# A change to a kernel

A Trainium2 kernel in raw Bass. Each change is traced through the code before it is run; then its result is given, and at the end why.

## The inputs

From the reference program:

~~~python
D_MODEL = 1024
BATCH = 1
SEQ = 256
DEPTH = 2
D_MIX = D_MODEL
N_MIXERS = 4
GROUP_W = D_MIX // N_MIXERS
MLA_HEADS = 4
MLA_V = GROUP_W // MLA_HEADS
MLA_NOPE = MLA_V
MLA_ROPE = MLA_NOPE // 2
MLA_Q_RANK = D_MODEL // 4
MLA_KV_RANK = D_MODEL // 8
ROPE_THETA = 10000.0
MAX_START = 4096
CONV_CH = GROUP_W
CONV_K = 3
GMLP_GROUPS = 4
GMLP_CHUNK = 128
NSA_HEADS = 4
NSA_DH = GROUP_W // NSA_HEADS
CMP_LEN = 32
CMP_STRIDE = 16
CMP_HIDDEN = 4 * NSA_DH
SEL_LEN = 64
N_SELECT = 16
WINDOW = 512
Q_BLOCK = 128
FORCE_SCORE = 1e4
D_FF = 7 * D_MODEL // 2
N_EXPERTS = 8
TOP_K = 2
EPS = 1e-6
NEG = -1e30
IN_SIZES = (MLA_Q_RANK, MLA_KV_RANK, MLA_ROPE,
            CONV_CH, CONV_CH, CONV_CH,
            GROUP_W, GROUP_W,
            NSA_HEADS * NSA_DH,
            NSA_DH, NSA_DH, NSA_DH, NSA_DH, NSA_DH, NSA_DH,
            NSA_HEADS * 3)
D_IN = sum(IN_SIZES)
kernel_name = 'hybrid_mla_conv_gmlp_nsa_moe'
~~~

The reference program's inputs, by name, type and shape:

~~~text
x: float32 [1, 256, 1024]
positions: int32 [1, 256]
attn_norm: float32 [2, 1024]
w_in: float32 [2, 1024, 2348]
mla_q_norm: float32 [2, 256]
mla_w_uq: float32 [2, 256, 384]
mla_kv_norm: float32 [2, 128]
mla_w_ukv: float32 [2, 128, 512]
conv_w: float32 [2, 3, 256]
gmlp_ln: float32 [2, 256]
gmlp_w_s: float32 [2, 4, 128, 128]
gmlp_b_s: float32 [2, 4, 128]
nsa_pe_k: float32 [2, 32, 64]
nsa_w1_k: float32 [2, 2048, 256]
nsa_w2_k: float32 [2, 256, 64]
nsa_pe_v: float32 [2, 32, 64]
nsa_w1_v: float32 [2, 2048, 256]
nsa_w2_v: float32 [2, 256, 64]
group_norm: float32 [2, 4, 256]
w_o: float32 [2, 1024, 1024]
ffn_norm: float32 [2, 1024]
dense_w_gate: float32 [1, 1024, 3584]
dense_w_up: float32 [1, 1024, 3584]
dense_w_down: float32 [1, 3584, 1024]
moe_router: float32 [1, 1024, 8]
moe_w_gate: float32 [1, 8, 1024, 3584]
moe_w_up: float32 [1, 8, 1024, 3584]
moe_w_down: float32 [1, 8, 3584, 1024]
final_norm: float32 [1024]
~~~

## The kernel

This version passes the check below. Parts that the changes do not touch are left out, as marked.

~~~python
from contextlib import ExitStack
import concourse.bass as bass
from concourse import mybir
ALU = mybir.AluOpType
ACT = mybir.ActivationFunctionType
F32 = mybir.dt.float32
F32R = mybir.dt.float32r
I32 = mybir.dt.int32
AX_X = mybir.AxisListType.X
P = 128
EPS = 1e-6
NEG = -1e30
HUGE = 3.0e38
NOPE, ROPE, HEADS = 64, 32, 4
QK = NOPE + ROPE
HALF = ROPE // 2
DH = 64
CMP_STRIDE, CMP_LEN = 16, 32
TWO_PI_HI = 6.28125
TWO_PI_LO = 0.0019353071795864769
ROUND_MAGIC = 12582912.0
PI_SAFE = 3.1415925
W = 512
RING = 3
PARTS = 3
def hybrid_trunk(nc, x, positions, rope_inv, attn_norm, w_in, mla_q_norm, mla_w_uq, mla_kv_norm, mla_w_ukv,
# ... lines 27 to 29 left out
    _, SEQ, D = x.shape
    L = attn_norm.shape[0]
    NB = SEQ // P
    KT = D // P
    D_IN = w_in.shape[2]
# ... lines 35 to 37 left out
    GW = D // 4
    QR, KVR = mla_q_norm.shape[1], mla_kv_norm.shape[1]
    NC = SEQ // CMP_STRIDE - CMP_LEN // CMP_STRIDE + 1
    CH = nsa_w1_k.shape[2]
# ... lines 42 to 44 left out
    (CQ, CKV, KR, CB, CC, CHV, GU, GV, NQ, NKC, NVC, NKS, NVS, NKW, NVW, NGL, END) = at
    assert END == D_IN
    IN_CHUNKS = [(c, min(W, D_IN - c)) for c in range(0, D_IN, W)]
    NIN = len(IN_CHUNKS)
    MIX = NIN + 4
    assert MIX % RING == 0
    ORDER = [(0, 0, 0), (0, 0, 1), (1, 0, 0), (1, 0, 1)]
# ... lines 52 to 60 left out
    row_at, rows = {}, 0
    for name, n in (("attn", L * KT), ("ffn", L * KT), ("q", L * QR // P), ("kv", L * KVR // P),
                    ("group", L * KT), ("bs", L * 4), ("pe_k", L * 16), ("pe_v", L * 16)):
        row_at[name] = rows
        rows += n
    assert rows <= P
    with ExitStack() as ctx:
        def sb(name, shape, dt=F32):
            return ctx.enter_context(nc.sbuf_tensor(name, shape, dt))
        def sem(name):
            return ctx.enter_context(nc.semaphore(name))
        bank = [ctx.enter_context(nc.psum_tensor(f"bank{i}", [P, W], F32)) for i in range(8)]
# ... lines 73 to 77 left out
        vrows = sb("vrows", [P, P])
        cols = sb("cols", [P, P])
        ident = sb("ident", [P, P])
# ... lines 81 to 83 left out
        shift = sb("shift", [P, 2, P])
        carry = sb("carry", [P, 2, P])
# ... lines 86 to 90 left out
        pos_i = sb("pos_i", [P, NB], I32)
        pos_f = sb("pos_f", [P, NB])
        inv = sb("inv", [P, HALF])
        ang = sb("ang", [P, NB, HALF])
        turns = sb("turns", [P, NB, HALF])
        sin_t = sb("sin_t", [P, NB, HALF])
        cos_t = sb("cos_t", [P, NB, HALF])
        ln_row = sb("ln_row", [P, L, GW])
        cw_row = sb("cw_row", [P, L, 3 * GW])
        fin_row = sb("fin_row", [P, D])
        w_uq = sb("w_uq", [P, L, QR // P, HEADS * QK])
        w_ukv = sb("w_ukv", [P, L, HEADS * 2 * DH])
        w2 = sb("w2", [P, L, 2, CH // P, DH])
        ws_raw = y[:, 0, :].rearrange("p (g j) -> p g j", g=L * 4)
        wsT = sb("wsT", [P, L * 4, P])
        w_r = sb("w_r", [P, KT, E])
        bn = sb("bn", [P, NB, 6])
        mv = sb("mv", [P, NB, 2])
        hidT = sb("hidT", [P, 2, CH // P, 16])
        hidR = sb("hidR", [P, CH // P, HEADS, 32])
# ... lines 111 to 122 left out
        ms = sb("ms", [P, 16])
        rs = sb("rs", [P, 16])
# ... lines 125 to 134 left out
        cnt = sb("cnt", [P, 2])
# ... lines 136 to 149 left out
        proj = tsb("proj", [P, NB, D_IN])
        junk = tsb("junk", [P, D])
        gel = tsb("gel", [P, NB, 2 * GW])
        conv_u = tsb("conv_u", [P, NB, GW])
        conv_k = tsb("conv_k", [P, 3, NB, GW])
        cn = tsb("cn", [P, NB, QR + KVR])
        cT = tsb("cT", [P, 3, SEQ])
        q5 = tsb("q5", [P, NB, HEADS + 1, QK])
        kk = tsb("kk", [P, NB, HEADS, QK])
        vv = tsb("vv", [P, NB, HEADS, DH])
        rt = tsb("rt", [P, 4, NB, HEADS + 1, HALF])
        qT = tsb("qT", [P, HEADS, SEQ])
        kT = tsb("kT", [P, HEADS, SEQ])
        nqT = tsb("nqT", [P, HEADS, SEQ])
        nkT = tsb("nkT", [P, 2, SEQ])
# ... lines 165 to 179 left out
        loaded = [sem(f"ring_loaded{i}") for i in range(RING)]
        landed = [sem(f"piece_landed{i}") for i in range(2 * RING)]
        s_hi = sem("high_part_ready")
        s_lo = sem("low_part_ready")
# ... lines 184 to 191 stand in the diff
        s_cols = sem("columns_ready")
        s_wsp = sem("ws_turned")
        s_wsc = sem("ws_copied")
        s_ws = sem("ws_masked")
        s_ang = sem("angles_ready")
        s_sin = sem("sines_ready")
# ... lines 198 to 206 left out
        s_pp = sem("projection_in_psum")
        s_pea = sem("projection_out_by_scalar")
        s_pev = sem("projection_out_by_vector")
        s_h = sem("residual_ready")
        s_gel = sem("gelu_ready")
        s_gex = sem("gate_exp_ready")
        s_cms = sem("latent_mean_square")
        s_crs = sem("latent_scale")
        s_cn = sem("latent_scaled")
        s_cp = sem("latent_turned")
        s_cT = sem("latent_ready")
        s_qp = sem("q_and_kv_in_psum")
        s_qa = sem("q_and_kv_out")
        s_rope = sem("rope_done")
        s_qTp = sem("mla_qk_turned")
        s_qT = sem("mla_qk_ready")
        s_nTp = sem("nsa_qk_turned")
        s_nT = sem("nsa_qk_ready")
# ... lines 225 to 227 left out
        s_hg = sem("compress_hidden_ready")
        s_hr = sem("compress_hidden_repeated")
# ... lines 230 to 233 left out
        s_pc = sem("compressed_probs")
        s_pcp = sem("compressed_probs_turned")
        s_pcT = sem("compressed_probs_ready")
# ... lines 237 to 242 stand in the diff
        s_sv = sem("gmlp_mixed")
        s_sp = sem("scores_in_psum")
        s_mx = sem("row_max_ready")
# ... lines 246 to 274 left out
        def columns(name, i):
            c = row_at[name] + i
            return cols[:, c:c + 1]
        def ring_ready(eng, q):
            eng.wait_ge(loaded[q % RING], 16 * (q // RING + 1))
        def piece_ready(eng, f, j):
            eng.wait_ge(landed[j % (2 * RING)], f * (16 * PIECES // (2 * RING)) + 16 * (j // (2 * RING) + 1))
# ... lines 282 to 286 left out
        def split_schedule(split, silu, product, turned_out, others):
            for j in range(PIECES + 1):
                if j - PARTS >= 0:
                    part, n, hh = ORDER[j - PARTS]
# ... lines 291 to 301 left out
        YE_AT = 2
        SCATTER_AFTER = 1
        ADD_AT = 4
# ... lines 305 to 322 stand in the diff
        small(ws_raw[:, :, :], gmlp_w_s.rearrange("l g i j -> i (l g) j"))
        for l in range(L):
            small(ln_row[:, l, :], gmlp_ln[l:l + 1, :].to_broadcast([P, GW]))
            small(cw_row[:, l, :], conv_w[l:l + 1].rearrange("l k c -> l (k c)").to_broadcast([P, 3 * GW]))
            small(w_uq[:, l, :, :], mla_w_uq[l].rearrange("(k p) n -> p k n", p=P))
# ... lines 328 to 332 left out
        SMALL = 16 * len(small_loads)
# ... lines 334 to 338 left out
        def _(sp):
# ... lines 340 to 346 left out
            def load(q, dst, src):
                l, j = divmod(q, MIX)
                if j >= RING:
                    sp.wait_ge(*reader(q - RING))
                elif l:
                    sp.wait_ge(s_hi, PIECES - 2 * RING + 2 * (j + 1))
                    sp.wait_ge(s_lo, PIECES - 2 * RING + 2 * (j + 1))
                sp.dma_start(dst, src).then_inc(loaded[q % RING], 16)
            def tiled(q):
# ... lines 356 to 362 stand in the diff
                    load(q, wtile[q % RING].rearrange("p (k n) -> p k n", k=16),
                         w1[l].rearrange("(k p) n -> p k n", p=P))
                    q += 1
# ... lines 366 to 368 left out
            def load_ffn(f, l, wg, wu, wd):
                for j, (part, n, hh) in enumerate(ORDER):
                    if j < 2 * RING:
                        sp.wait_ge(*reader(MIX * (l + 1) - RING + j // 2))
                    past(sp, s_hi, f * PIECES + (j - 2 * RING + 1))
                    past(sp, s_lo, f * PIECES + (j - 2 * RING + 1))
                    if part < 2:
                        src = (wg, wu)[part][hh * D // 2:(hh + 1) * D // 2, n * W:(n + 1) * W]
                        k = KT // 2
                    else:
                        src = wd[n * W + hh * W // 2:n * W + (hh + 1) * W // 2, :]
                        k = 2
                    sp.dma_start(piece_in[j % (2 * RING)].rearrange("p (k n) -> p k n", k=k),
                                 src.rearrange("(k p) n -> p k n", p=P)).then_inc(landed[j % (2 * RING)], 16)
# ... lines 383 to 390 left out
            sp.wait_ge(s_over, 1)
# ... lines 392 to 396 left out
            sp.wait_ge(s_y, 2 * L + 1)
            for b in range(NB):
                sp.dma_start(out[0, b * P:(b + 1) * P, :], xs[:, b, :]).then_inc(s_out, 16)
            sp.wait_ge(s_out, 16 * NB)
        @block.gpsimd
        def _(pool):
            pc_n = [0]
            def link(ins):
# ... lines 405 to 413 stand in the diff
            pool.wait_ge(s_zero, 1)
            link(pool.iota(iota_i[:, :], [[1, P]], base=0, channel_multiplier=0))
            link(pool.affine_select(out=ident[:, :], in_=ident[:, :], compare_op=ALU.not_equal, fill=1.0,
                                    base=0, pattern=[[-1, P]], channel_multiplier=1))
            link(pool.affine_select(out=amask[:, :], in_=amask[:, :], compare_op=ALU.is_ge, fill=NEG,
                                    base=0, pattern=[[-1, P]], channel_multiplier=1))
            link(pool.affine_select(out=tri[:, :], in_=tri[:, :], compare_op=ALU.is_gt, fill=0.0,
                                    base=0, pattern=[[1, P]], channel_multiplier=-1))
            for s in (1, 2):
                link(pool.affine_select(out=shift[:, s - 1, :], in_=shift[:, s - 1, :], compare_op=ALU.not_equal,
                                        fill=1.0, base=s, pattern=[[-1, P]], channel_multiplier=1))
                link(pool.affine_select(out=carry[:, s - 1, :], in_=carry[:, s - 1, :], compare_op=ALU.not_equal,
                                        fill=1.0, base=s - P, pattern=[[-1, P]], channel_multiplier=1))
            for b in range(NB):
                link(pool.affine_select(out=cmask[:, b, :], in_=cmask[:, b, :], compare_op=ALU.is_ge, fill=NEG,
                                        base=b * P - (CMP_LEN - 1), pattern=[[-CMP_STRIDE, 16]],
                                        channel_multiplier=1))
                link(pool.affine_select(out=cvalid[:, b:b + 1], in_=cvalid[:, b:b + 1], compare_op=ALU.is_ge,
                                        fill=0.0, base=b * P - (CMP_LEN - 1), pattern=[[0, 1]],
                                        channel_multiplier=1))
            pool.tensor_copy(iota_s[:, :], iota_i[:, :]).then_inc(s_const, 1)
# ... lines 435 to 448 stand in the diff
                root(ms[:, 8:8 + 4 * NB], rs[:, 8:8 + 4 * NB], 4 * NB, s_rs)
                pool.wait_ge(s_ms, 3 * l + 3)
                root(ms[:, 0:NB], rs[:, 0:NB], NB, s_rs)
            pool.wait_ge(s_ms, 3 * L + 1)
            root(ms[:, 0:NB], rs[:, 0:NB], NB, s_rs)
        @block.tensor
        def _(pe):
            def mm(o, lhsT, rhs, start, stop):
                return nc.tensor.matmul(o, lhsT, rhs, start=start, stop=stop)
            def turn(o, src, n=P):
                return nc.tensor.transpose(o, src, ident[0:n, 0:n])
            def turn_rows(t):
                pe.wait_ge(s_xs, t + 1)
                for k in range(KT):
                    for b in range(NB):
                        i = turn(bank[k // 2][:, (k % 2) * SEQ + b * P:(k % 2) * SEQ + (b + 1) * P],
# ... lines 465 to 470 stand in the diff
                for j, (c, n) in enumerate(IN_CHUNKS):
# ... lines 472 to 477 stand in the diff
                            done = NIN * l + (m - 4) // 2 + 1
                            pe.wait_ge(s_pea if m % 2 == 0 else s_pev, done)
                        for k in range(KT):
# ... lines 481 to 528 stand in the diff
                    ring_ready(pe, q)
# ... lines 530 to 547 stand in the diff
                for t in range(CH // P):
# ... lines 549 to 562 stand in the diff
                        c = (b * HEADS + hd) * 16
                        i = mm(bank[4][:, c:c + NC], nqT[0:DH, hd, b * P:(b + 1) * P], kcT[0:DH, 0:NC], True, True)
                i.then_inc(s_scp, 1)
                pe.wait_ge(s_qT, l + 1)
            def scores(l, n):
                kind, b, hs = UNITS[n]
                m = l * NU + n
                if n < 2:
                    pe.wait_ge(s_qT, l + 1)
# ... lines 572 to 633 left out
            def ffn(f, blocks, others={}):
# ... lines 635 to 638 left out
                def turn_hidden(n):
# ... lines 640 to 643 left out
                    last.then_inc(s_hT, 1)
                def piece(j):
# ... lines 646 to 674 left out
                    last.then_inc(s_used, 1)
                for j in range(PIECES - 2):
# ... lines 677 to 679 left out
                    part, n, hh = ORDER[j]
# ... lines 681 to 685 left out
            def gather(n):
                pe.wait_ge(s_gm, n + 1)
                for k in range(KT):
                    for b in range(NB):
                        last = mm(bank[6 + k // 4][:, (k % 4) * P:(k % 4 + 1) * P], xs[:, b, k * P:(k + 1) * P],
                                  gm[:, b, :], b == 0, b == NB - 1)
                last.then_inc(s_xep, 1)
            def turn_gates(n):
                for b in range(NB):
# ... lines 695 to 710 stand in the diff
                mix(l)
                attend(l)
                pe.wait_ge(s_y, 2 * l + 1)
# ... lines 714 to 732 left out
            mm(bank[1][:, 2 * E:3 * E], ones[:, :], rsg[:, 1, 1, :], False, True).then_inc(s_rk, 1)
            def scatter(m):
# ... lines 735 to 739 left out
                last.then_inc(s_ysp, 1)
# ... lines 741 to 752 left out
            with pe.Fori(0, MAX_OVER) as i:
                with pe.If(n_over > i):
# ... lines 755 to 762 left out
                    ffn(n, 1)
                    scatter(n)
        @block.scalar
# ... lines 766 to 774 stand in the diff
            def square(src, scale, total):
                if sq[0]:
                    act.wait_ge(s_achain, sq[0])
                sq[0] += 1
                nc.scalar.activation(junk[:, 0:src.shape[-1]], src, ACT.Square, scale=scale,
                                     accum_out=total).then_inc(s_achain, 1)
            def squares_done(signal):
                act.wait_ge(s_achain, sq[0])
                act.sem_inc(signal, 1)
# ... lines 784 to 787 left out
            def turned(t, name, first):
                for k in (0, 1, 4, 5):
                    act.wait_ge(s_xp, XB * t + k // 2 + 1)
                    copy(xT[:, k, :], bank[k // 2][:, (k % 2) * SEQ:(k % 2 + 1) * SEQ],
                         columns(name, first + k)).then_inc(s_xTa, 1)
            act.wait_ge(s_x, 16 * NB)
            mean_squares(h, 0)
# ... lines 795 to 806 stand in the diff
                    mean_squares(h, 0)
                turned(3 * l, "attn", KT * l)
# ... lines 809 to 846 stand in the diff
                def turned_probs(n):
                    m = l * NU + n
# ... lines 849 to 851 left out
                    copy(probT[:, n % 2, :], bank[2 + n % 2][:, :]).then_inc(s_tc, 1)
# ... lines 853 to 876 left out
                if l == 0:
                    act.wait_ge(s_xTa, 12)
                    act.wait_ge(s_xTv, 12)
                    for k in range(0, KT, 4):
                        copy(xh[:, k:k + 4, :], xT[:, k:k + 4, :]).then_inc(s_xh, 1)
                    def ffn(f, blocks, others={}):
                        def split(j):
                            piece_ready(act, f, j)
                            past(act, s_used, f * PIECES + (j - PARTS + 1))
                            copy(part_h[:, j % PARTS, :], piece_in[j % (2 * RING)]).then_inc(s_hi, 1)
# ... lines 887 to 907 left out
            def gates_out(n):
                act.wait_ge(s_ggp, n + 1)
                copy(ggT[:, :, :].rearrange("p b t -> p (b t)"), bank[3][:, 0:NB * P]).then_inc(s_ggT, 1)
# ... lines 911 to 920 left out
            act.wait_ge(s_h, 2 * L)
            mean_squares(h, 0)
        @block.vector
        def _(dve):
            ch = [0]
            def link(ins):
                ch[0] += 1
                ins.then_inc(s_chain, 1)
                dve.wait_ge(s_chain, ch[0])
            def tt(o, a, b, op):
                return nc.vector.tensor_tensor(o, a, b, op)
            def ts(o, a, s1, s2, op0, op1=None):
                if op1 is None:
# ... lines 934 to 953 stand in the diff
                if t:
                    dve.wait_ge(s_xp, XB * t)
                for b in range(NB):
                    i = ts(xs[:, b, :], src[:, b, :], rs[:, b:b + 1], None, ALU.mult)
                i.then_inc(s_xs, 1)
            def turned(t, name, first):
                if t == 0:
                    dve.wait_ge(s_cols, 1)
                for k in (2, 3, 6, 7):
                    dve.wait_ge(s_xp, XB * t + k // 2 + 1)
                    ts(xT[:, k, :], bank[k // 2][:, (k % 2) * SEQ:(k % 2 + 1) * SEQ], columns(name, first + k), None,
                       ALU.mult).then_inc(s_xTv, 1)
            for l in range(L):
                scale_rows(h, 3 * l)
                turned(3 * l, "attn", KT * l)
# ... lines 969 to 986 stand in the diff
                    for a in range(2):
                        c = row_at[name] + 16 * l + 8 * a
# ... lines 989 to 1008 stand in the diff
                x1, x2 = q5[:, :, :, NOPE:NOPE + HALF], q5[:, :, :, NOPE + HALF:]
                five = [P, NB, HEADS + 1, HALF]
                cos_b = cos_t[:, :, None, :].to_broadcast(five)
                sin_b = sin_t[:, :, None, :].to_broadcast(five)
# ... lines 1013 to 1016 left out
                tt(x1, rt[:, 0], rt[:, 1], ALU.subtract)
                link(tt(x2, rt[:, 2], rt[:, 3], ALU.add))
                for b in range(NB):
# ... lines 1020 to 1030 stand in the diff
                        out=y[:, :, 2 * GW + g * DH:2 * GW + (g + 1) * DH],
# ... lines 1032 to 1037 stand in the diff
                    i = nc.vector.tensor_copy(vcd[32 * hd:32 * hd + 32, hd * DH:(hd + 1) * DH],
                                              bank[3][32 * hd:32 * hd + 32, 64:64 + DH])
                i.then_inc(s_kc, 1)
# ... lines 1041 to 1049 left out
                tt(sc[:, :, 0:NC], sc[:, :, 0:NC], scm[:, :, None].to_broadcast([P, NB * HEADS, NC]),
                   ALU.subtract).then_inc(s_scm, 1)
# ... lines 1052 to 1096 left out
                tt(y[:, :, 3 * GW:], nsa_t[:, 0], nsa_t[:, 1], ALU.add).then_inc(s_y, 1)
# ... lines 1098 to 1116 left out
                if l == 0:
                    dve.wait_ge(s_xTa, 12)
                    dve.wait_ge(s_xTv, 12)
                    for j, k in enumerate(range(0, KT, 4)):
                        dve.wait_ge(s_xh, j + 1)
                        tt(xl[:, k:k + 4, :], xT[:, k:k + 4, :], xh[:, k:k + 4, :].bitcast(F32),
                           ALU.subtract).then_inc(s_xl, 1)
# ... lines 1124 to 1261 left out
def kernel(**inputs):
# ... lines 1263 to 1269 left out
    for name in _INS:
        a = _np.ascontiguousarray(rope_inv if name == 'rope_inv' else inputs[name])
        arrays[f"in_{name}_dram"] = a
        args.append(nc.dram_tensor(f"in_{name}_dram", a.shape, _mybir.dt.from_np(a.dtype), kind="ExternalInput").ap())
    shape = tuple(inputs['x'].shape)
    args.append(nc.dram_tensor("out_0_dram", shape, F32, kind="ExternalOutput").ap())
# ... lines 1276 to 1278 left out
~~~

## The check

Each version is built for the chip and then run in the instruction-level simulator with its race detector on. The run must end, and the outputs must be finite and agree with the reference within bounds. A version can fail by a data race, a semaphore race, a deadlock, NaN or inf, wrong values, a read of memory that it has not written, or a refusal by the build. The simulator fills memory that was never written with NaN and refuses most reads of bytes that still belong to an earlier tile.

## Change 1, to the kernel above

~~~diff
--- before.py
+++ after.py
@@ -184,8 +184,10 @@
         s_used = sem("piece_used")
         s_xh = sem("ffn_rows_high")
         s_xl = sem("ffn_rows_low")
+        s_rows = sem("vectors_loaded")
         s_small = sem("small_loaded")
         s_x = sem("x_loaded")
+        s_vz = sem("vectors_zeroed")
         s_zero = sem("zeroed")
         s_const = sem("constants_built")
         s_rt = sem("rows_turned")
@@ -237,6 +239,7 @@
         s_oc = sem("compressed_out")
         s_cu = sem("conv_taps_ready")
         s_cv = sem("conv_in_psum")
+        s_yc = sem("conv_out")
         s_mv = sem("gmlp_variance")
         s_grs = sem("gmlp_scale")
         s_gv = sem("gmlp_v_ready")
@@ -305,18 +308,20 @@
         SLOTS_AT = 12
         GATHER_AFTER = 23
         ROWS_AT = PIECES - 1
+        row_loads = []
         small_loads = []
+        def row(name, n, src):
+            row_loads.append((vrows[row_at[name]:row_at[name] + n, :], src))
         def small(dst, src):
             small_loads.append((dst, src))
-        small(vrows[row_at["attn"]:row_at["attn"] + L * KT, :], attn_norm.rearrange("l (k p) -> (l k) p", p=P))
-        small(vrows[row_at["ffn"]:row_at["ffn"] + L * KT, :], ffn_norm.rearrange("l (k p) -> (l k) p", p=P))
-        small(vrows[row_at["q"]:row_at["q"] + L * QR // P, :], mla_q_norm.rearrange("l (k p) -> (l k) p", p=P))
-        small(vrows[row_at["kv"]:row_at["kv"] + L * KVR // P, :], mla_kv_norm.rearrange("l (k p) -> (l k) p", p=P))
-        small(vrows[row_at["group"]:row_at["group"] + L * KT, :],
-              group_norm.rearrange("l g (k p) -> (l g k) p", p=P))
-        small(vrows[row_at["bs"]:row_at["bs"] + L * 4, :], gmlp_b_s.rearrange("l g p -> (l g) p"))
-        small(vrows[row_at["pe_k"]:row_at["pe_k"] + L * 16, :], nsa_pe_k.rearrange("l (a b) d -> (l a) (b d)", b=2))
-        small(vrows[row_at["pe_v"]:row_at["pe_v"] + L * 16, :], nsa_pe_v.rearrange("l (a b) d -> (l a) (b d)", b=2))
+        row("attn", L * KT, attn_norm.rearrange("l (k p) -> (l k) p", p=P))
+        row("ffn", L * KT, ffn_norm.rearrange("l (k p) -> (l k) p", p=P))
+        row("q", L * QR // P, mla_q_norm.rearrange("l (k p) -> (l k) p", p=P))
+        row("kv", L * KVR // P, mla_kv_norm.rearrange("l (k p) -> (l k) p", p=P))
+        row("group", L * KT, group_norm.rearrange("l g (k p) -> (l g k) p", p=P))
+        row("bs", L * 4, gmlp_b_s.rearrange("l g p -> (l g) p"))
+        row("pe_k", L * 16, nsa_pe_k.rearrange("l (a b) d -> (l a) (b d)", b=2))
+        row("pe_v", L * 16, nsa_pe_v.rearrange("l (a b) d -> (l a) (b d)", b=2))
         for b in range(NB):
             small(pos_i[:, b:b + 1], positions[0, b * P:(b + 1) * P].rearrange("(p o) -> p o", o=1))
         small(inv[:, :], rope_inv.to_broadcast([P, HALF]))
@@ -356,7 +361,10 @@
                 return wtile[q % RING].rearrange("p (k n) -> p k n", k=KT)
             def load_mixer(l):
                 q = chunk_mix[l]
-                for c, n in IN_CHUNKS:
+                for j, (c, n) in enumerate(IN_CHUNKS):
+                    if l == 0 and j == RING:
+                        for dst, src in small_loads:
+                            sp.dma_start(dst, src).then_inc(s_small, 16)
                     load(q, tiled(q)[:, :, 0:n], w_in[l, :, c:c + n].rearrange("(k p) n -> p k n", p=P))
                     q += 1
                 for w1 in (nsa_w1_k, nsa_w1_v):
@@ -405,9 +413,10 @@
                 pc_n[0] += 1
                 ins.then_inc(s_pchain, 1)
                 pool.wait_ge(s_pchain, pc_n[0])
+            pool.memset(vrows[:, :], 0.0).then_inc(s_vz, 1)
             for t, v in ((ident, 0.0), (amask, 0.0), (tri, 1.0), (ones, 1.0), (neghalf, -0.5), (hidR, 0.0),
                          (vcd, 0.0), (pc, 0.0), (shift, 0.0), (carry, 0.0), (cmask, 0.0), (cvalid, 1.0),
-                         (cnt, 0.0), (vrows, 0.0)):
+                         (cnt, 0.0)):
                 ap = t[tuple(slice(None) for _ in t.shape)]
                 last = pool.memset(ap, v)
             last.then_inc(s_zero, 1)
@@ -435,14 +444,16 @@
             def root(src, dst, n, signal):
                 link(pool.tensor_scalar(src, src, EPS, None, ALU.add))
                 pool.tensor_tensor(dst, src, neghalf[:, 0:n], ALU.pow).then_inc(signal, 1)
-            pool.wait_ge(s_wsc, 1)
-            pool.affine_select(out=wsT[:, :, :], in_=wsT[:, :, :], compare_op=ALU.is_ge, fill=0.0,
-                               base=0, pattern=[[0, L * 4], [1, P]], channel_multiplier=-1).then_inc(s_ws, 1)
             for l in range(L):
                 pool.wait_ge(s_ms, 3 * l + 1)
                 root(ms[:, 0:NB], rs[:, 0:NB], NB, s_rs)
                 pool.wait_ge(s_cms, l + 1)
                 root(ms[:, 2:2 + 2 * NB], rs[:, 2:2 + 2 * NB], 2 * NB, s_crs)
+                if l == 0:
+                    pool.wait_ge(s_wsc, 1)
+                    pool.affine_select(out=wsT[:, :, :], in_=wsT[:, :, :], compare_op=ALU.is_ge, fill=0.0,
+                                       base=0, pattern=[[0, L * 4], [1, P]],
+                                       channel_multiplier=-1).then_inc(s_ws, 1)
                 pool.wait_ge(s_mv, l + 1)
                 root(mv[:, :, 1], rs[:, 6:6 + NB], NB, s_grs)
                 pool.wait_ge(s_ms, 3 * l + 2)
@@ -465,6 +476,31 @@
                                  xs[:, b, k * P:(k + 1) * P])
                     if k % 2:
                         i.then_inc(s_xp, 1)
+            def turn_latents(l):
+                pe.wait_ge(s_cn, l + 1)
+                for k in range(3):
+                    for b in range(NB):
+                        i = turn(bank[2 + k // 2][:, (k % 2) * SEQ + b * P:(k % 2) * SEQ + (b + 1) * P],
+                                 cn[:, b, k * P:(k + 1) * P])
+                i.then_inc(s_cp, 1)
+                if l == 0:
+                    pe.wait_ge(s_small, SMALL)
+                    for g in range(L * 4):
+                        i = turn(bank[g // 4][:, (g % 4) * P:(g % 4 + 1) * P], ws_raw[:, g, :])
+                    i.then_inc(s_wsp, 1)
+            def conv(l):
+                pe.wait_ge(s_cu, l + 1)
+                if l == 0:
+                    pe.wait_ge(s_wsc, 1)
+                for b in range(NB):
+                    o = bank[1][:, b * GW:(b + 1) * GW]
+                    mm(o, ident[:, :], conv_k[:, 2, b, :], True, False)
+                    for s in (1, 2):
+                        last = mm(o, shift[:, s - 1, :], conv_k[:, 2 - s, b, :], False, b == 0 and s == 2)
+                    if b:
+                        for s in (1, 2):
+                            last = mm(o, carry[:, s - 1, :], conv_k[:, 2 - s, b - 1, :], False, s == 2)
+                last.then_inc(s_cv, 1)
             def project(l):
                 pe.wait_ge(s_xTa, 4 * (3 * l) + 4)
                 pe.wait_ge(s_xTv, 4 * (3 * l) + 4)
@@ -472,6 +508,10 @@
                     q = chunk_mix[l] + j
                     ring_ready(pe, q)
                     w = wtile[q % RING].rearrange("p (k n) -> p k n", k=KT)
+                    if j == NIN - 2:
+                        turn_latents(l)
+                    if j == NIN - 1:
+                        conv(l)
                     for b in range(NB):
                         m = NB * j + b
                         if m >= 4:
@@ -481,48 +521,52 @@
                             i = mm(bank[4 + m % 4][:, 0:n], xT[:, k, b * P:(b + 1) * P], w[:, k, 0:n],
                                    k == 0, k == KT - 1)
                         i.then_inc(s_pp, 1)
+            def turn_mla(l):
+                pe.wait_ge(s_rope, l + 1)
+                pe.wait_ge(s_qa, l + 1)
+                for hd in range(HEADS):
+                    for b in range(NB):
+                        cs = slice((hd % 2) * SEQ + b * P, (hd % 2) * SEQ + (b + 1) * P)
+                        turn(bank[2 * (hd // 2)][0:QK, cs], q5[:, b, hd, :])
+                        i = turn(bank[6 + hd // 2][0:QK, cs], kk[:, b, hd, :])
+                i.then_inc(s_qTp, 1)
             def mix(l):
+                pe.wait_ge(s_cT, l + 1)
+                pe.wait_ge(s_pev, NIN * l + NIN - 1)
+                for b in range(NB):
+                    for k in range(QR // P):
+                        mm(bank[2 * b][:, 0:HEADS * QK], cT[:, k, b * P:(b + 1) * P], w_uq[:, l, k, :],
+                           k == 0, k == QR // P - 1)
+                mm(bank[3][:, :], cT[:, 2, 0:P], w_ukv[:, l, :], True, True)
+                mm(bank[7][:, :], cT[:, 2, P:2 * P], w_ukv[:, l, :], True, True).then_inc(s_qp, 1)
                 out_a = NIN * (l + 1)
                 pe.wait_ge(s_pea, out_a)
                 pe.wait_ge(s_pev, out_a)
                 for hd in range(HEADS):
                     for b in range(NB):
-                        turn(bank[hd // 2][0:DH, (hd % 2) * SEQ + b * P:(hd % 2) * SEQ + (b + 1) * P],
+                        turn(bank[4 + hd // 2][0:DH, (hd % 2) * SEQ + b * P:(hd % 2) * SEQ + (b + 1) * P],
                              proj[:, b, NQ + hd * DH:NQ + (hd + 1) * DH])
                 for j, c in enumerate((NKS, NKW)):
                     for b in range(NB):
-                        i = turn(bank[2][0:DH, j * SEQ + b * P:j * SEQ + (b + 1) * P], proj[:, b, c:c + DH])
+                        i = turn(bank[6][0:DH, j * SEQ + b * P:j * SEQ + (b + 1) * P], proj[:, b, c:c + DH])
                 i.then_inc(s_nTp, 1)
+                pe.wait_ge(s_yc, l + 1)
                 for j, c in enumerate((NKC, NVC)):
                     for odd in range(2):
                         for b in range(NB):
-                            i = mm(bank[3][odd * DH:(odd + 1) * DH, j * P + b * DH:j * P + (b + 1) * DH],
+                            i = mm(bank[1][odd * DH:(odd + 1) * DH, j * P + b * DH:j * P + (b + 1) * DH],
                                    proj[:, b, c:c + DH], ident[:, odd::2], True, True)
                 i.then_inc(s_zp, 1)
-                pe.wait_ge(s_cn, l + 1)
-                for k in range(3):
-                    for b in range(NB):
-                        i = turn(bank[4 + k // 2][:, (k % 2) * SEQ + b * P:(k % 2) * SEQ + (b + 1) * P],
-                                 cn[:, b, k * P:(k + 1) * P])
-                i.then_inc(s_cp, 1)
-                pe.wait_ge(s_cu, l + 1)
-                for b in range(NB):
-                    o = bank[6][:, b * GW:(b + 1) * GW]
-                    mm(o, ident[:, :], conv_k[:, 2, b, :], True, False)
-                    for s in (1, 2):
-                        last = mm(o, shift[:, s - 1, :], conv_k[:, 2 - s, b, :], False, b == 0 and s == 2)
-                    if b:
-                        for s in (1, 2):
-                            last = mm(o, carry[:, s - 1, :], conv_k[:, 2 - s, b - 1, :], False, s == 2)
-                last.then_inc(s_cv, 1)
-                pe.wait_ge(s_cT, l + 1)
+                pe.wait_ge(s_gv, l + 1)
                 pe.wait_ge(s_nT, l + 1)
-                for b in range(NB):
-                    for k in range(QR // P):
-                        mm(bank[b][:, 0:HEADS * QK], cT[:, k, b * P:(b + 1) * P], w_uq[:, l, k, :],
-                           k == 0, k == QR // P - 1)
-                mm(bank[2][:, :], cT[:, 2, 0:P], w_ukv[:, l, :], True, True)
-                mm(bank[7][:, :], cT[:, 2, P:2 * P], w_ukv[:, l, :], True, True).then_inc(s_qp, 1)
+                if l == 0:
+                    pe.wait_ge(s_ws, 1)
+                for b in range(NB):
+                    for g in range(4):
+                        c = GW + g * DH
+                        i = mm(bank[5][:, b * GW + g * DH:b * GW + (g + 1) * DH], wsT[:, l * 4 + g, :],
+                               gel[:, b, c:c + DH], True, True)
+                i.then_inc(s_sv, 1)
                 pe.wait_ge(s_blk, l + 1)
                 for j in range(2):
                     q = chunk_mix[l] + NIN + j
@@ -530,18 +574,11 @@
                     w = wtile[q % RING].rearrange("p (k n) -> p k n", k=16)
                     for t in range(CH // P):
                         for k in range(16):
-                            i = mm(bank[4][:, j * 32 + t * 16:j * 32 + t * 16 + NC], w[:, k, t * P:(t + 1) * P],
+                            i = mm(bank[1][:, j * 32 + t * 16:j * 32 + t * 16 + NC], w[:, k, t * P:(t + 1) * P],
                                    blk[:, j, k // 8, :, k % 8], k == 0, k == 15)
                     i.then_inc(s_hp, 1)
-                pe.wait_ge(s_gv, l + 1)
-                if l == 0:
-                    pe.wait_ge(s_ws, 1)
-                for b in range(NB):
-                    for g in range(4):
-                        c = GW + g * DH
-                        i = mm(bank[5][:, b * GW + g * DH:b * GW + (g + 1) * DH], wsT[:, l * 4 + g, :],
-                               gel[:, b, c:c + DH], True, True)
-                i.then_inc(s_sv, 1)
+                    if j == 0:
+                        turn_mla(l)
                 pe.wait_ge(s_hr, l + 1)
                 for t in range(CH // P):
                     mm(bank[3][0:DH, 0:NC], w2[:, l, 0, t, :], hidT[:, 0, t, 0:NC], t == 0, t == CH // P - 1)
@@ -549,14 +586,6 @@
                     i = mm(bank[3][:, 64:64 + DH], hidR[:, t, :, :].rearrange("p h c -> p (h c)"),
                            w2[:, l, 1, t, :], t == 0, t == CH // P - 1)
                 i.then_inc(s_kcp, 1)
-                pe.wait_ge(s_rope, l + 1)
-                pe.wait_ge(s_qa, l + 1)
-                for hd in range(HEADS):
-                    for b in range(NB):
-                        cs = slice((hd % 2) * SEQ + b * P, (hd % 2) * SEQ + (b + 1) * P)
-                        turn(bank[hd // 2][0:QK, cs], q5[:, b, hd, :])
-                        i = turn(bank[(2, 7)[hd // 2]][0:QK, cs], kk[:, b, hd, :])
-                i.then_inc(s_qTp, 1)
                 pe.wait_ge(s_kc, l + 1)
                 for b in range(NB):
                     for hd in range(HEADS):
@@ -695,16 +724,12 @@
                     last = turn(bank[3][:, b * P:(b + 1) * P], gg[:, b, :])
                 last.then_inc(s_ggp, 1)
             pe.wait_ge(s_const, 1)
-            pe.wait_ge(s_small, SMALL)
+            pe.wait_ge(s_rows, 16 * len(row_loads))
             turn(bank[7][:, 0:P], vrows[:, :]).then_inc(s_rt, 1)
-            for g in range(L * 4):
-                i = turn(bank[5 + g // 4][:, (g % 4) * P:(g % 4 + 1) * P], ws_raw[:, g, :])
-            i.then_inc(s_wsp, 1)
             for l in range(L):
                 turn_rows(3 * l)
                 if l == 0:
                     pe.wait_ge(s_cols, 1)
-                    pe.wait_ge(s_wsc, 1)
                 else:
                     pe.wait_ge(s_h, 2)
                 project(l)
@@ -766,9 +791,9 @@
         def _(act):
             for b in range(NB):
                 act.dma_start(h[:, b, :], x[0, b * P:(b + 1) * P, :]).then_inc(s_x, 16)
-            act.wait_ge(s_zero, 1)
-            for dst, src in small_loads:
-                act.dma_start(dst, src).then_inc(s_small, 16)
+            act.wait_ge(s_vz, 1)
+            for dst, src in row_loads:
+                act.dma_start(dst, src).then_inc(s_rows, 16)
             def copy(dst, src, scale=1.0):
                 return nc.scalar.activation(dst, src, ACT.Copy, scale=scale)
             sq = [0]
@@ -795,12 +820,6 @@
             act.wait_ge(s_rt, 1)
             copy(cols[:, :], bank[7][:, 0:P]).then_inc(s_cols, 1)
             act.wait_ge(s_cols, 1)
-            act.wait_ge(s_wsp, 1)
-            copy(wsT[:, 0:4, :].rearrange("p g j -> p (g j)"), bank[5][:, :])
-            copy(wsT[:, 4:8, :].rearrange("p g j -> p (g j)"), bank[6][:, :]).then_inc(s_wsc, 1)
-            act.wait_ge(s_ang, 1)
-            nc.scalar.activation(sin_t[:, :, :], turns[:, :, :], ACT.Sin)
-            nc.scalar.activation(cos_t[:, :, :], ang[:, :, :], ACT.Sin).then_inc(s_sin, 1)
             for l in range(L):
                 if l:
                     act.wait_ge(s_h, 2)
@@ -809,38 +828,53 @@
                 for j, (c, n) in enumerate(IN_CHUNKS):
                     act.wait_ge(s_pp, NIN * NB * l + NB * j + 1)
                     copy(proj[:, 0, c:c + n], bank[4 + (NB * j) % 4][:, 0:n]).then_inc(s_pea, 1)
-                act.wait_ge(s_pea, NIN * (l + 1))
-                act.wait_ge(s_pev, NIN * (l + 1))
-                for b in range(NB):
-                    square(proj[:, b, CQ:CQ + QR], QR ** -0.5, ms[:, 2 + b:3 + b])
-                    square(proj[:, b, CKV:CKV + KVR], KVR ** -0.5, ms[:, 4 + b:5 + b])
-                squares_done(s_cms)
-                nc.scalar.activation(gel[:, :, :], proj[:, :, GU:GU + 2 * GW], ACT.Gelu_apprx_tanh).then_inc(s_gel, 1)
-                act.wait_ge(s_nTp, l + 1)
-                for j in range(2):
-                    copy(nqT[0:DH, 2 * j:2 * j + 2, :].rearrange("p h t -> p (h t)"), bank[j][0:DH, :], DH ** -0.5)
-                copy(nkT[0:DH, :, :].rearrange("p h t -> p (h t)"), bank[2][0:DH, :]).then_inc(s_nT, 1)
-                act.wait_ge(s_cp, l + 1)
-                for k in range(2):
-                    copy(cT[:, k, :], bank[4][:, k * SEQ:(k + 1) * SEQ], columns("q", 2 * l + k))
-                copy(cT[:, 2, :], bank[5][:, 0:SEQ], columns("kv", l)).then_inc(s_cT, 1)
+                    if j == 0:
+                        act.wait_ge(s_pea, NIN * l + 1)
+                        act.wait_ge(s_pev, NIN * l + 1)
+                        for b in range(NB):
+                            square(proj[:, b, CQ:CQ + QR], QR ** -0.5, ms[:, 2 + b:3 + b])
+                            square(proj[:, b, CKV:CKV + KVR], KVR ** -0.5, ms[:, 4 + b:5 + b])
+                        squares_done(s_cms)
+                    if j == NIN - 3:
+                        act.wait_ge(s_cp, l + 1)
+                        for k in range(2):
+                            copy(cT[:, k, :], bank[4][:, k * SEQ:(k + 1) * SEQ], columns("q", 2 * l + k))
+                        copy(cT[:, 2, :], bank[5][:, 0:SEQ], columns("kv", l)).then_inc(s_cT, 1)
+                        if l == 0:
+                            act.wait_ge(s_wsp, 1)
+                            copy(wsT[:, 0:4, :].rearrange("p g j -> p (g j)"), bank[0][:, :])
+                            copy(wsT[:, 4:8, :].rearrange("p g j -> p (g j)"), bank[1][:, :]).then_inc(s_wsc, 1)
+                    if j == NIN - 2:
+                        act.wait_ge(s_pea, NIN * l + NIN - 1)
+                        act.wait_ge(s_pev, NIN * l + NIN - 1)
+                        nc.scalar.activation(gel[:, :, :], proj[:, :, GU:GU + 2 * GW], ACT.Gelu_apprx_tanh).then_inc(s_gel, 1)
+                        if l == 0:
+                            act.wait_ge(s_ang, 1)
+                            nc.scalar.activation(sin_t[:, :, :], turns[:, :, :], ACT.Sin)
+                            nc.scalar.activation(cos_t[:, :, :], ang[:, :, :], ACT.Sin).then_inc(s_sin, 1)
                 act.wait_ge(s_qp, l + 1)
                 for b in range(NB):
-                    copy(q5[:, b, 0:HEADS, :], bank[b][:, 0:HEADS * QK].rearrange("p (h d) -> p h d", h=HEADS))
-                    kv = bank[(2, 7)[b]][:, :].rearrange("p (h d) -> p h d", h=HEADS)
+                    copy(q5[:, b, 0:HEADS, :], bank[2 * b][:, 0:HEADS * QK].rearrange("p (h d) -> p h d", h=HEADS))
+                    kv = bank[(3, 7)[b]][:, :].rearrange("p (h d) -> p h d", h=HEADS)
                     copy(kk[:, b, :, 0:NOPE], kv[:, :, 0:NOPE])
                     copy(vv[:, b, :, :], kv[:, :, NOPE:])
                     i = copy(q5[:, b, HEADS, NOPE:QK], proj[:, b, KR:KR + ROPE])
                 i.then_inc(s_qa, 1)
+                act.wait_ge(s_nTp, l + 1)
+                for j in range(2):
+                    copy(nqT[0:DH, 2 * j:2 * j + 2, :].rearrange("p h t -> p (h t)"), bank[4 + j][0:DH, :], DH ** -0.5)
+                copy(nkT[0:DH, :, :].rearrange("p h t -> p (h t)"), bank[6][0:DH, :]).then_inc(s_nT, 1)
+                act.wait_ge(s_qTp, l + 1)
+                for j in range(2):
+                    copy(qT[0:QK, 2 * j:2 * j + 2, :].rearrange("p h t -> p (h t)"), bank[2 * j][0:QK, :], QK ** -0.5)
+                    i = copy(kT[0:QK, 2 * j:2 * j + 2, :].rearrange("p h t -> p (h t)"), bank[6 + j][0:QK, :])
+                i.then_inc(s_qT, 1)
+                act.wait_ge(s_pea, NIN * (l + 1))
+                act.wait_ge(s_pev, NIN * (l + 1))
                 act.wait_ge(s_hp, 2 * l + 2)
-                nc.scalar.activation(hidT[:, :, :, 0:NC], bank[4][:, 0:64].rearrange(
+                nc.scalar.activation(hidT[:, :, :, 0:NC], bank[1][:, 0:64].rearrange(
                     "p (j t c) -> p j t c", j=2, t=2)[:, :, :, 0:NC], ACT.Gelu_apprx_tanh).then_inc(s_hg, 1)
                 nc.scalar.activation(gexp[:, :, :], proj[:, :, NGL:END], ACT.Exp, scale=-1.0).then_inc(s_gex, 1)
-                act.wait_ge(s_qTp, l + 1)
-                for j in range(2):
-                    copy(qT[0:QK, 2 * j:2 * j + 2, :].rearrange("p h t -> p (h t)"), bank[j][0:QK, :], QK ** -0.5)
-                    i = copy(kT[0:QK, 2 * j:2 * j + 2, :].rearrange("p h t -> p (h t)"), bank[(2, 7)[j]][0:QK, :])
-                i.then_inc(s_qT, 1)
                 act.wait_ge(s_scm, l + 1)
                 nc.scalar.activation(pc[:, :, :, 0:NC].rearrange("p b h c -> p (b h) c"), sc[:, :, 0:NC],
                                      ACT.Exp).then_inc(s_pc, 1)
@@ -934,20 +968,6 @@
                     return nc.vector.tensor_scalar(o, a, s1, None, op0)
                 return nc.vector.tensor_scalar(o, a, s1, s2, op0, op1)
             dve.wait_ge(s_const, 1)
-            dve.wait_ge(s_small, SMALL)
-            link(nc.vector.tensor_copy(pos_f[:, :], pos_i[:, :]))
-            for b in range(NB):
-                link(ts(ang[:, b, :], inv[:, :], pos_f[:, b:b + 1], None, ALU.mult))
-            link(ts(turns[:, :, :], ang[:, :, :], 0.15915494309189535, ROUND_MAGIC, ALU.mult, ALU.add))
-            link(ts(turns[:, :, :], turns[:, :, :], -ROUND_MAGIC, None, ALU.add))
-            for part in (TWO_PI_HI, TWO_PI_LO):
-                link(ts(sin_t[:, :, :], turns[:, :, :], part, None, ALU.mult))
-                link(tt(ang[:, :, :], ang[:, :, :], sin_t[:, :, :], ALU.subtract))
-            link(ts(turns[:, :, :], ang[:, :, :], PI_SAFE, -PI_SAFE, ALU.min, ALU.max))
-            link(ts(ang[:, :, :], ang[:, :, :], 1.5707963267948966, None, ALU.add))
-            link(ts(cos_t[:, :, :], ang[:, :, :], PI_SAFE, -6.283185307179586, ALU.is_gt, ALU.mult))
-            link(tt(ang[:, :, :], ang[:, :, :], cos_t[:, :, :], ALU.add))
-            ts(ang[:, :, :], ang[:, :, :], PI_SAFE, -PI_SAFE, ALU.min, ALU.max).then_inc(s_ang, 1)
             link(ts(w8[:, :], iota_s[:, 0:E], -1.0, float(E), ALU.mult, ALU.add))
             def scale_rows(src, t):
                 dve.wait_ge(s_rs, t + 1)
@@ -969,18 +989,51 @@
                 for j, (c, n) in enumerate(IN_CHUNKS):
                     dve.wait_ge(s_pp, NIN * NB * l + NB * j + 2)
                     nc.vector.tensor_copy(proj[:, 1, c:c + n], bank[4 + (NB * j + 1) % 4][:, 0:n]).then_inc(s_pev, 1)
-                dve.wait_ge(s_pea, NIN * (l + 1))
-                dve.wait_ge(s_pev, NIN * (l + 1))
-                link(tt(conv_u[:, :, :], proj[:, :, CC:CC + GW], proj[:, :, CHV:CHV + GW], ALU.mult))
-                for k in range(3):
-                    w = cw_row[:, l:l + 1, k * GW:(k + 1) * GW].to_broadcast([P, NB, GW])
-                    i = tt(conv_k[:, k, :, :], conv_u[:, :, :], w, ALU.mult)
-                i.then_inc(s_cu, 1)
-                dve.wait_ge(s_crs, l + 1)
-                for b in range(NB):
-                    ts(cn[:, b, 0:QR], proj[:, b, CQ:CQ + QR], rs[:, 2 + b:3 + b], None, ALU.mult)
-                    i = ts(cn[:, b, QR:], proj[:, b, CKV:CKV + KVR], rs[:, 4 + b:5 + b], None, ALU.mult)
-                i.then_inc(s_cn, 1)
+                    if j == 1:
+                        dve.wait_ge(s_crs, l + 1)
+                        for b in range(NB):
+                            ts(cn[:, b, 0:QR], proj[:, b, CQ:CQ + QR], rs[:, 2 + b:3 + b], None, ALU.mult)
+                            i = ts(cn[:, b, QR:], proj[:, b, CKV:CKV + KVR], rs[:, 4 + b:5 + b], None, ALU.mult)
+                        i.then_inc(s_cn, 1)
+                    if j == NIN - 3:
+                        dve.wait_ge(s_pea, NIN * l + j + 1)
+                        dve.wait_ge(s_pev, NIN * l + j + 1)
+                        link(tt(conv_u[:, :, :], proj[:, :, CC:CC + GW], proj[:, :, CHV:CHV + GW], ALU.mult))
+                        for k in range(3):
+                            w = cw_row[:, l:l + 1, k * GW:(k + 1) * GW].to_broadcast([P, NB, GW])
+                            i = tt(conv_k[:, k, :, :], conv_u[:, :, :], w, ALU.mult)
+                        i.then_inc(s_cu, 1)
+                        if l == 0:
+                            dve.wait_ge(s_small, SMALL)
+                            link(nc.vector.tensor_copy(pos_f[:, :], pos_i[:, :]))
+                            for b in range(NB):
+                                link(ts(ang[:, b, :], inv[:, :], pos_f[:, b:b + 1], None, ALU.mult))
+                            link(ts(turns[:, :, :], ang[:, :, :], 0.15915494309189535, ROUND_MAGIC, ALU.mult, ALU.add))
+                            link(ts(turns[:, :, :], turns[:, :, :], -ROUND_MAGIC, None, ALU.add))
+                            for part in (TWO_PI_HI, TWO_PI_LO):
+                                link(ts(sin_t[:, :, :], turns[:, :, :], part, None, ALU.mult))
+                                link(tt(ang[:, :, :], ang[:, :, :], sin_t[:, :, :], ALU.subtract))
+                            link(ts(turns[:, :, :], ang[:, :, :], PI_SAFE, -PI_SAFE, ALU.min, ALU.max))
+                            link(ts(ang[:, :, :], ang[:, :, :], 1.5707963267948966, None, ALU.add))
+                            link(ts(cos_t[:, :, :], ang[:, :, :], PI_SAFE, -6.283185307179586, ALU.is_gt, ALU.mult))
+                            link(tt(ang[:, :, :], ang[:, :, :], cos_t[:, :, :], ALU.add))
+                            ts(ang[:, :, :], ang[:, :, :], PI_SAFE, -PI_SAFE, ALU.min, ALU.max).then_inc(s_ang, 1)
+                    if j == NIN - 2:
+                        dve.wait_ge(s_gel, l + 1)
+                        for b in range(NB):
+                            link(nc.vector.bn_stats(bn[:, b, :], gel[:, b, GW:]))
+                            i = nc.vector.bn_aggr(mv[:, b, :], bn[:, b, :])
+                        i.then_inc(s_mv, 1)
+                        dve.wait_ge(s_grs, l + 1)
+                        for b in range(NB):
+                            link(ts(gel[:, b, GW:], gel[:, b, GW:], mv[:, b, 0:1], rs[:, 6 + b:7 + b],
+                                    ALU.subtract, ALU.mult))
+                        tt(gel[:, :, GW:], gel[:, :, GW:], ln_row[:, l:l + 1, :].to_broadcast([P, NB, GW]),
+                           ALU.mult).then_inc(s_gv, 1)
+                        dve.wait_ge(s_cv, l + 1)
+                        tt(y[:, :, GW:2 * GW], bank[1][:, :].rearrange("p (b n) -> p b n", b=NB),
+                                proj[:, :, CB:CB + GW], ALU.mult).then_inc(s_yc, 1)
+                        dve.wait_ge(s_yc, l + 1)
                 dve.wait_ge(s_zp, l + 1)
                 for j, name in enumerate(("pe_k", "pe_v")):
                     z = bank[3][:, j * P:(j + 1) * P].rearrange("p (c r) -> p c r", r=8)
@@ -989,20 +1042,6 @@
                         pe_ = cols[:, None, c:c + 8].to_broadcast([P, NC, 8])
                         i = tt(blk[:, j, a, :, :], z[:, a:a + NC, :], pe_, ALU.add)
                 i.then_inc(s_blk, 1)
-                dve.wait_ge(s_gel, l + 1)
-                for b in range(NB):
-                    link(nc.vector.bn_stats(bn[:, b, :], gel[:, b, GW:]))
-                    i = nc.vector.bn_aggr(mv[:, b, :], bn[:, b, :])
-                i.then_inc(s_mv, 1)
-                dve.wait_ge(s_grs, l + 1)
-                for b in range(NB):
-                    link(ts(gel[:, b, GW:], gel[:, b, GW:], mv[:, b, 0:1], rs[:, 6 + b:7 + b],
-                            ALU.subtract, ALU.mult))
-                tt(gel[:, :, GW:], gel[:, :, GW:], ln_row[:, l:l + 1, :].to_broadcast([P, NB, GW]),
-                   ALU.mult).then_inc(s_gv, 1)
-                dve.wait_ge(s_cv, l + 1)
-                link(tt(y[:, :, GW:2 * GW], bank[6][:, :].rearrange("p (b n) -> p b n", b=NB),
-                        proj[:, :, CB:CB + GW], ALU.mult))
                 dve.wait_ge(s_qa, l + 1)
                 if l == 0:
                     dve.wait_ge(s_sin, 1)
@@ -1020,11 +1059,6 @@
                     i = nc.vector.tensor_copy(kk[:, b, :, NOPE:],
                                               q5[:, b, HEADS:HEADS + 1, NOPE:].to_broadcast([P, HEADS, ROPE]))
                 i.then_inc(s_rope, 1)
-                dve.wait_ge(s_hg, l + 1)
-                for t in range(CH // P):
-                    i = nc.vector.tensor_copy(hidR[:, t, :, 0:NC],
-                                              hidT[:, 1, t:t + 1, 0:NC].to_broadcast([P, HEADS, NC]))
-                i.then_inc(s_hr, 1)
                 dve.wait_ge(s_sv, l + 1)
                 for g in range(4):
                     link(nc.vector.scalar_tensor_tensor(
@@ -1032,6 +1066,11 @@
                         in0=bank[5][:, :].rearrange("p (b n) -> p b n", b=NB)[:, :, g * DH:(g + 1) * DH],
                         scalar=columns("bs", 4 * l + g), in1=gel[:, :, g * DH:(g + 1) * DH],
                         op0=ALU.add, op1=ALU.mult))
+                dve.wait_ge(s_hg, l + 1)
+                for t in range(CH // P):
+                    i = nc.vector.tensor_copy(hidR[:, t, :, 0:NC],
+                                              hidT[:, 1, t:t + 1, 0:NC].to_broadcast([P, HEADS, NC]))
+                i.then_inc(s_hr, 1)
                 dve.wait_ge(s_kcp, l + 1)
                 nc.vector.tensor_copy(kcT[0:DH, 0:NC], bank[3][0:DH, 0:NC])
                 for hd in range(HEADS):
~~~

### Trace

1. Hunks in order.
- New semaphores: `s_rows`, `s_vz`, `s_yc`.
- `row_loads` splits the `vrows` loads from `small_loads`. The small loads move to the SP queue, before chunk j=3 of layer 0.
- Pool: `vrows` is zeroed first (`s_vz`), and the `wsT` mask moves after the latent root.
- PE: `turn_latents` (banks 2, 3, plus `ws` into banks 0, 1) and `conv` (bank 1) now run inside `project`.
- PE `turn_mla` (banks 0, 2, 6, 7) and `mix` are reordered: q in banks 0 and 2, kv in 3 and 7, nsa turns in 4, 5, 6, compress input in bank 1, gmlp in bank 5, hidden in bank 1.
- The old `ws` turn and its waits are dropped from the prologue.
- ACT: row loads wait on `s_vz`; latent squares, `cT`, `wsT`, gelu and sines move into the chunk loop; the later copies are renumbered.
- DVE: angles, latent scaling, conv taps, the gmlp norm and the conv product move into the chunk loop; the `hidR` copy moves after the gmlp product.

2. Sizes. Summing `IN_SIZES`: 256+128+32+768+512+256+384+12 = 2348. So NIN = 5 (the last chunk has 300 columns), MIX = 9, and 9 % 3 = 0. In `project`, m = 2j+b uses bank 4 + m%4: j=0 → 4,5; j=1 → 6,7; j=2 → 4,5; j=3 → 6,7; j=4 → 4,5. `turn_latents` runs at j=3 and `conv` at j=4.

3. Loads. Is `vrows` zeroed before its loads? ACT waits `s_vz` 1, raised by the memset itself, then issues 8 DMAs adding 16 each to `s_rows`. PE waits `16 * len(row_loads)` = 128, the full total. The small DMAs still total `SMALL` on `s_small`, and these consumers wait for that full total: PE for `ws_raw`, DVE for `pos_i`/`inv`. `cw_row` is first used in the j=2 block on DVE before DVE's `s_small` wait. Does anything order that read? DVE there has waited `s_crs`, `s_pea` 3 and `s_pev` 3. Chunk q=3 is not needed for those, so `s_small` is implied by none of them. The line `w = cw_row[:, l:l + 1, ...]` feeds `conv_k` ahead of `dve.wait_ge(s_small, SMALL)`. `cw_row` is filled by `small(cw_row[:, l, :], ...)`. So in layer 0 the taps are read with no wait on their DMA: a race, with unwritten memory if the DMA is late. Did an earlier DVE wait cover it? The old prologue wait `dve.wait_ge(s_small, SMALL)` is deleted. `s_cn` to `turn_latents` to `s_small` runs on PE after DVE's j=1, and gives DVE nothing before `s_pp` 8. This one stands.

4. How late would that DMA be? SP issues it after the first three weight loads, without a reader wait. PE's j=0..2 matmuls need those three loads, while the small DMAs follow immediately behind them. They may well have landed by DVE's j=2, but nothing orders them; the Trainium skill's DMA page gives only the completion semaphore as ordering.

5. `turn_latents` against its reader. PE writes `turn(bank[2 + k // 2][:, ...], cn[...])`, so k=0,1 → bank 2 and k=2 → bank 3. ACT, in the j == 2 block, waits `s_cp` and then runs `copy(cT[:, k, :], bank[4][...])` and `copy(cT[:, 2, :], bank[5][:, 0:SEQ], ...)`. Do banks 4 and 5 hold latents? No: they hold projection m=4 and m=5 (columns 1024 to 1535). `cT` therefore becomes wrong finite data.

6. Is that read ordered against the next writer of banks 4 and 5? PE m=8 writes bank 4 after `pe.wait_ge(s_pea, done)` with done = 5l + (8-4)//2 + 1 = 5l+3. The third `s_pea` increment belongs to the j=2 projection copy, which ACT issues before the `cT` copies. `conv` sits between and waits `s_cu`, which DVE raises after `s_pea` 5l+3: again before `cT`. In layer 0 `conv` also waits `s_wsc`, raised by a later ACT copy, and ScalarE's queue is strict FIFO, so layer 0 is held. In layer 1 that wait is absent (`if l == 0`). m=8 on bank 4 and m=9 on bank 5 (which waits `s_pev` 8) then have no edge from ACT's `cT` reads. That is a PSUM write against an unordered read by another engine.

7. Bank 5 in layer 0. DVE reads bank 5 for m=5 after `s_pp` 6, while ACT reads bank 5 after `s_cp`. `s_cp` follows DVE's j=1 work only, so the two reads are unordered in the same bank. The PSUM page of the Trainium skill counts read against read by two engines as a collision.

8. Compress input. PE writes `bank[1][odd * DH:...]` and raises `s_zp`; DVE still reads `z = bank[3][:, j * P:(j + 1) * P]`. Bank 3 holds kv from `w_ukv`, so `blk` gets wrong finite values, and ACT's kv copies from bank 3 are not ordered with that read either.

9. Deadlock test. `s_cms` needs chunk 0 only. `s_crs` → DVE j=1 → `s_cn` → PE j=3 → `s_cp` → ACT j=2 → `s_wsc` → `conv`. Pool takes `s_wsc` before `s_mv`, and `s_mv` follows `s_gel` at ACT j=3, which comes after `s_wsc`. DVE j=3 waits `s_cv`, met before PE's j=4 matmuls. In `mix`, `s_nT` needs `s_qp` and `s_nTp`, both issued earlier; `s_rope` needs `s_qa` and `s_sin`; `hidR` needs `s_hg`, which needs `s_hp` 2l+2, and `turn_mla` precedes the second half of it. No cycle is found.

10. Other renumbered banks. q: 0 and 2 written, `bank[2 * b]` read. kv: 3 and 7 written, `(3, 7)[b]` read. nsa: 4, 5, 6 on both sides. mla turns: `2 * (hd // 2)` and `6 + hd // 2` match `2 * j` and `6 + j`. `ws`: 0 and 1 on both sides. Hidden: bank 1 on both sides.

11. Weighing. Two readers were left on old banks (steps 5 and 8), and `cw_row` lost its wait (step 3). Wrong values would follow on every schedule, but they show only at the end of the run. The unordered accesses to `cw_row` in layer 0, to bank 5 in layer 0 and to banks 4 and 5 in layer 1 are met during the run, under a race detector. The forecast is a data race first, with wrong values as the alternative.

Verdict before the run: it fails with a data race (chance of passing: 2 in 100).

### Result

The version failed with a data race.

~~~text
PsumBankConflict: PSUM bank conflict (core 0): Activation READ(bank5) and the earlier DVE READ(bank5) both use PSUM bank 5, partitions 0-31, and nothing orders them: the earlier instruction is DVE instruction #14 and engine Activation is only synchronized with DVE instructions through #13.
Prior Instruction I-5937 : DVE TensorCopy wait:S[projection_in_psum]>=6 out=[dt.float32@proj_set+3372:[[4696, 128], [1, 512]]] in=[dt.float32@bank5_set:[[512, 128], [1, 512]]]  update:S[projection_out_by_vector]++1
Current Instruction I-4783 : ACT Activation out=[dt.float32@cT_set+512:[[768, 128], [1, 256]]] in=[dt.float32@bank5_set:[[512, 128], [1, 256]], 0, dt.float32@cols_set+36:[[128, 128], [1, 1]], 0] func=ActivationFunctionType.Copy  update:S[latent_ready]++1
~~~

## Trying a fix

Steps 5 and 7 found it: the Activation writing `cT_set+512` reads bank 5 unordered against the DVE TensorCopy that waits `projection_in_psum` 6. The reads must follow `turn_latents` to banks 2 and 3. Steps 8 and 3 name the companions: `z` and the `cw_row` wait.

~~~diff
--- before.py
+++ after.py
@@ -839,6 +839,6 @@
                         act.wait_ge(s_cp, l + 1)
                         for k in range(2):
-                            copy(cT[:, k, :], bank[4][:, k * SEQ:(k + 1) * SEQ], columns("q", 2 * l + k))
-                        copy(cT[:, 2, :], bank[5][:, 0:SEQ], columns("kv", l)).then_inc(s_cT, 1)
+                            copy(cT[:, k, :], bank[2][:, k * SEQ:(k + 1) * SEQ], columns("q", 2 * l + k))
+                        copy(cT[:, 2, :], bank[3][:, 0:SEQ], columns("kv", l)).then_inc(s_cT, 1)
                         if l == 0:
                             act.wait_ge(s_wsp, 1)
@@ -999,4 +999,6 @@
                         dve.wait_ge(s_pea, NIN * l + j + 1)
                         dve.wait_ge(s_pev, NIN * l + j + 1)
+                        if l == 0:
+                            dve.wait_ge(s_small, SMALL)
                         link(tt(conv_u[:, :, :], proj[:, :, CC:CC + GW], proj[:, :, CHV:CHV + GW], ALU.mult))
                         for k in range(3):
@@ -1005,5 +1007,4 @@
                         i.then_inc(s_cu, 1)
                         if l == 0:
-                            dve.wait_ge(s_small, SMALL)
                             link(nc.vector.tensor_copy(pos_f[:, :], pos_i[:, :]))
                             for b in range(NB):
@@ -1037,5 +1038,5 @@
                 dve.wait_ge(s_zp, l + 1)
                 for j, name in enumerate(("pe_k", "pe_v")):
-                    z = bank[3][:, j * P:(j + 1) * P].rearrange("p (c r) -> p c r", r=8)
+                    z = bank[1][:, j * P:(j + 1) * P].rearrange("p (c r) -> p c r", r=8)
                     for a in range(2):
                         c = row_at[name] + 16 * l + 8 * a
~~~

The `cT` copies now read what `s_cp` announces, and `mix` rewrites banks 2 and 3 only after `s_cT`. Bank 1 passes from `conv` through `s_yc`, `s_zp` and `s_blk` to the hidden product. The moved `s_small` wait cannot block, since SP issues those loads before chunk 3 without a reader wait. What remains is an overlap of `tsb` tiles in left-out lines, which the first message may have hidden; a pass is likely. Chance of passing: 85 in 100.

The patched version passed the check.

The run confirms the patched version as a whole; it was not run on a chip. The patch cures the bank fault by reading where the turns are written, adds no semaphore, and keeps the change's overlap apart from layer 0's taps, which now wait for all the small loads. No run tested the `z` and `cw_row` hunks alone; the printed lines call for both. The feared `tsb` overlap did not show. The printed lines show no other place to mend.

## Why change 1 failed

The deciding rule, in the message and on the Trainium skill's PSUM page: two engines may not touch one bank and quadrant unordered, reads included.

Before the change ACT waited `s_pea` and `s_pev` at `NIN * (l + 1)`, so the projection copies were done, and banks 4 and 5 did hold latents.

A run on a chip would go wrong too: overlapping reads raise `PSUM_COLLISION` with mostly wrong data, and `cT` would be wrong regardless.

The trace in hindsight. Step 7 decided it, with the exact pair of reads and the reach of `s_cp`; step 5 gave the root, the stale bank numbers. Both hold.

Step 11 left open which race comes first; the message settles bank 5. Step 4's landing time for the small loads was a guess that no run tested.

The faults of steps 3 and 8 are mended in the patched version, but the failing run stopped at bank 5 and showed neither. Step 6's layer 1 hazard on banks 4 and 5 goes with the bank change. The pass agrees with step 9, which found no cycle.

To carry over. When a change moves a PSUM producer to other banks and its consumer into an earlier loop, match each reader's bank to its writer. Then check which engine's copies of that bank the reader's remaining wait still covers, since unordered reads of one bank and quadrant by two engines also conflict.
